# A change to a kernel

A Trainium2 kernel in raw Bass for eight cores. Each change is traced through the code before it is run; then its result is given, and at the end why.

## The inputs

From the reference program:

~~~python
D_MODEL = 1024
BATCH = 4
SEQ = 4096
DEPTH = 1
GRID_W = 64
NA_HEADS = 8
NA_HEAD_DIM = 64
NA_WIDTH = NA_HEADS * NA_HEAD_DIM
NA_WIN_ROWS = 8
NA_WIN_COLS = 16
F_GROUPS = 4
F_GROUP_DIM = 128
F_WIDTH = F_GROUPS * F_GROUP_DIM
MEM_TOKENS = 256
MEM_HEADS = 4
MEM_HEAD_DIM = 128
MEM_WIDTH = MEM_HEADS * MEM_HEAD_DIM
N_BRANCHES = 3
D_FF = 4 * D_MODEL
IN_WIDTH = 3 * NA_WIDTH + F_WIDTH + MEM_WIDTH + N_BRANCHES * D_MODEL
EPS = 1e-6
NEG_INF = -1e30
def setup_inputs(seed: int = 0) -> dict:
    key = jax.random.key(seed)
    ks = jax.random.split(key, 20)
    f32 = jnp.float32
    def w(k, shape, fan_in):
        return jax.random.normal(k, shape, f32) * (fan_in ** -0.5)
    def gain(k, n):
        return 1.0 + 0.02 * jax.random.normal(k, (n,), f32)
    return {
        "x": jax.random.normal(ks[0], (BATCH, SEQ, D_MODEL), f32),
        "mem": jax.random.normal(ks[1], (BATCH, MEM_TOKENS, D_MODEL), f32),
        "norm1_g": gain(ks[2], D_MODEL),
        "w_in": w(ks[3], (D_MODEL, IN_WIDTH), D_MODEL),
        "b_gate": 0.01 * jax.random.normal(ks[4], (N_BRANCHES * D_MODEL,), f32),
        "na_q_g": gain(ks[5], NA_HEAD_DIM),
        "na_k_g": gain(ks[6], NA_HEAD_DIM),
        "na_rpb": 0.1 * jax.random.normal(ks[7], (NA_HEADS, 2 * NA_WIN_ROWS - 1, 2 * NA_WIN_COLS - 1), f32),
        "w_na_o": w(ks[8], (NA_WIDTH, D_MODEL), NA_WIDTH),
        "w_f": w(ks[9], (F_WIDTH, D_MODEL), F_WIDTH),
        "mem_norm_g": gain(ks[10], D_MODEL),
        "w_mem_kv": w(ks[11], (D_MODEL, 2 * MEM_WIDTH), D_MODEL),
        "mem_q_g": gain(ks[12], MEM_HEAD_DIM),
        "mem_k_g": gain(ks[13], MEM_HEAD_DIM),
        "w_mem_o": w(ks[14], (MEM_WIDTH, D_MODEL), MEM_WIDTH),
        "w_out": w(ks[15], (D_MODEL, D_MODEL), D_MODEL),
        "norm2_g": gain(ks[16], D_MODEL),
        "w_ff1": w(ks[17], (D_MODEL, D_FF), D_MODEL),
        "w_ff2": w(ks[18], (D_FF, D_MODEL), D_FF),
    }
~~~

## The kernel

This version passes the check below. Parts that the changes do not touch are left out, as marked.

~~~python
from contextlib import ExitStack
import numpy as np
import ml_dtypes
import concourse.bass as bass
import concourse.mybir as mybir
from concourse.bass_utils import run_bass_kernel_spmd
F32 = mybir.dt.float32
BF16 = mybir.dt.bfloat16
AF = mybir.ActivationFunctionType
ALU = mybir.AluOpType
EPS = 1e-6
NEG = -1e30
D = 1024
# ... lines 14 to 21 left out
V_G1, V_G2, V_GM, V_BG, V_QG, V_KG, V_MQG, V_MKG = 0, 8, 16, 24, 48, 49, 50, 51
NVEC = 64
NBLK = 17
MEM_BLK = 5
def _mixed(*lists):
    return [it for its in zip(*lists) for it in its]
def _tb(kind, tb):
    return [(kind, tb, hp) for hp in range(4)]
def _vt(t0, n=4):
    return [("v", t, 0) for t in range(t0, t0 + n)]
ITEMS = (_vt(0) + _tb("k", 0) + _tb("q", 0) + _mixed(_vt(4), _tb("k", 1), _tb("q", 1))
# ... lines 33 to 35 left out
NORMED = [i for i, it in enumerate(ITEMS) if it[0] in ("k", "q", "mk")]
UNIT = {i: u for u, i in enumerate(NORMED)}
# ... lines 38 to 44 stand in the diff
def item_cols(it):
    return 256 if it[0] == "mk" or (it[0] == "k" and it[1] == 4) else 512
def blocks_needed(it):
    kind, a, b = it
    if kind in ("mk", "mv"):
        return MEM_BLK + 1
    last = a // 2 if kind == "v" else min(2 * a + 1, 8)
    return (last if last < MEM_BLK else last + 1) + 1
SB = [0]
for _n in range(64):
    SB.append(SB[-1] + (na_band(_n % 16)[1] + 1) // 2)
SCORE_BANKS, OUT_BANKS = (0, 1, 2, 7), (3, 4)
# ... lines 57 to 59 left out
KT_OFF, VA_OFF, QT_OFF = R1_OFF, R1_OFF + 9216, R1_OFF + 18576
KM_OFF, VM_OFF = R1_OFF + 26768, R1_OFF + 27792
W0 = R1_OFF + 28816
ARENA = W0 + 43008
def build():
    nc = bass.Bass("TRN2", target_bir_lowering=False)
    def dram(n, s, d, kind="ExternalInput"):
        return nc.dram_tensor(n, s, d, kind=kind).ap()
    xt_d = dram("xT", [16, 128, 2048], F32)
    memt_d = dram("memT", [128, 2048], F32)
    wqkv_d = dram("w_qkv", [3, 128, 8, 512], F32)
    wu_d = dram("w_u", [128, 8, 512], F32)
    wmq_d = dram("w_mq", [128, 8, 512], F32)
# ... lines 73 to 88 left out
    with st:
        def sb(n, s, d):
            return st.enter_context(nc.sbuf_tensor(n, s, d))
        def sem(n):
            return st.enter_context(nc.semaphore(n))
# ... lines 94 to 96 left out
        def regf(off, n):
            return ar[:, off:off + 2 * n].bitcast(F32)
        cst = sb("cst", [128, 4, 128], BF16)
        vec = sb("vec", [128, NVEC], F32)
# ... lines 101 to 103 left out
        ps = [st.enter_context(nc.psum_tensor("ps%d" % i, [128, 512], F32)) for i in range(8)]
        psb = [p[:].bitcast(BF16) for p in ps]
        ident, blk64, ones, row_dft = cst[:, 0, :], cst[:, 1, :], cst[:, 2, :], cst[:, 3, :]
        HT = reg(HT_OFF, 32768).rearrange("p (k t) -> p k t", k=8)
        KT = reg(KT_OFF, 9216).rearrange("p (h t) -> p h t", h=4)
        Va = reg(VA_OFF, NFR * 520).rearrange("p (f h e) -> p f h e", f=NFR, h=8)
        QT = reg(QT_OFF, 8192).rearrange("p (h t) -> p h t", h=4)
        kmT = reg(KM_OFF, 1024).rearrange("p (h t) -> p h t", h=4)
        vm = reg(VM_OFF, 1024).rearrange("p (c d) -> p c d", c=2)
# ... lines 113 to 119 left out
        wqkv = [reg(W0 + 30720 + 4096 * i, 4096).rearrange("p (k c) -> p k c", k=8) for i in range(3)]
# ... lines 121 to 127 left out
        nab = [reg(o, 3328).rearrange("p (c q) -> p c q", c=26) for o in (W0 + 26624, W0 + 15616)]
# ... lines 129 to 133 left out
        wmq = reg(QT_OFF, 4096).rearrange("p (k c) -> p k c", k=8)
        mtq = [regf(QT_OFF + 4096 + 1024 * i, 512) for i in range(3)]
        omT = reg(W0 + 8192, 8192).rearrange("p (k t) -> p k t", k=4)
        mqb = [reg(W0 + 24576 + 512 * i, 512) for i in range(2)]
        pt = [reg(W0 + 25600 + 512 * i, 512) for i in range(4)]
        msq = [reg(W0 + 27648 + 512 * i, 512) for i in range(2)]
        mtf = [regf(W0 + 28672 + 1024 * i, 512) for i in range(4)]
        Z = reg(W0 + 16384, 8192).rearrange("p (m t) -> p m t", m=4)
# ... lines 142 to 144 left out
        Wf2 = reg(R1_OFF + 8192, 4096).rearrange("p (m c) -> p m c", m=4)
        wf = reg(R1_OFF + 12288, 4096).rearrange("p (g c) -> p g c", g=4)
        cwf = reg(R1_OFF + 16384, 11 * 128).rearrange("p (n c) -> p n c", n=11)
        wout = reg(R1_OFF + 12288, 8192).rearrange("p (k c) -> p k c", k=8)
        tmpf = [regf(R1_OFF + 20480 + 1024 * i, 512) for i in range(6)]
        mT = upper
        x1 = [regf(W0 + 8192 * ((tb + 3) % 4), 4096).rearrange("p (k t) -> p k t", k=8) for tb in range(4)]
        nsq = [reg(R1_OFF + 8192 + 512 * i, 512) for i in range(4)]
        nrs = [regf(R1_OFF + 10240 + 1024 * i, 512) for i in range(2)]
        h2T = HT[:, :, 0:2048]
        ffw = [W0 + 32768, R1_OFF]
# ... lines 156 to 167 stand in the diff
        p_it, v_it = sem("p_it"), sem("v_it")
        f_sq, f_s, f_ln, f_ex = sem("f_sq"), sem("f_s"), sem("f_ln"), sem("f_ex")
        v_wu, g_qz, v_qz = sem("v_wu"), sem("g_qz"), sem("v_qz")
        d_nab, a_nab = [sem("d_nab%d" % i) for i in range(2)], sem("a_nab")
        p_s, a_e, v_pm, p_o = sem("p_s"), sem("a_e"), sem("v_pm"), sem("p_o")
        v_r, v_on, p_ot, a_ot = sem("v_r"), sem("v_on"), sem("p_ot"), sem("a_ot")
        p_u, v_u, p_x, a_x = sem("p_u"), sem("v_u"), sem("p_x"), sem("a_x")
        d_xo = [sem("d_xo%d" % i) for i in range(4)]
        d_xt, d_tab, p_z, az, vz = sem("d_xt"), sem("d_tab"), sem("p_z"), sem("a_z"), sem("v_z")
        d_wmq, p_mq, v_mq = sem("d_wmq"), sem("p_mq"), sem("v_mq")
# ... lines 178 to 184 stand in the diff
        p_x1, v_x1 = sem("p_x1"), sem("v_x1")
        n_sq, n_s, n_ln, n_rs, v_ht = sem("n_sq"), sem("n_s"), sem("n_ln"), sem("n_rs"), sem("v_ht")
        d_w1, d_w2 = [sem("d_w1_%d" % i) for i in range(2)], [sem("d_w2_%d" % i) for i in range(2)]
# ... lines 188 to 193 stand in the diff
                e.wait_ge(az, 2 * b + (1 if i == 0 else 2))
            else:
                e.wait_ge(vz, 3 * b + i)
        def sync_prog(e):
            e.dma_start(out=cst[:], in_=cst_d).then_inc(d_cst, 16)
# ... lines 199 to 211 stand in the diff
                e.wait_ge(a_x, i + 1)
                for c2 in range(2):
# ... lines 214 to 220 left out
            e.dma_start(out=cwf, in_=cwf_d).then_inc(d_cwf, 16)
# ... lines 222 to 229 left out
            for i in range(32):
                tb, d = i // 8, i % 8
                if d % 2 == 1 and i < 30:
                    e.wait_ge(v_f2, 7 * 32 + i + 1)
                    e.dma_start(out=y[tb, :, d - 1:d + 1, :], in_=x1[tb][:, d - 1:d + 1, :]).then_inc(d_y, 16)
                elif i >= 30:
                    e.wait_ge(v_f2, 7 * 32 + i + 1)
# ... lines 237 to 248 stand in the diff
            e.wait_ge(v_wu, 4)
            e.dma_start(out=wuf, in_=wu_d[:, 4:8, :]).then_inc(d_wu, 16)
            e.wait_ge(v_wu, 8)
            e.dma_start(out=nab[0], in_=nab_d[0]).then_inc(d_nab[0], 16)
# ... lines 253 to 256 left out
            for hp in range(1, 4):
                if hp == 1:
                    e.wait_ge(v_it, len(ITEMS))
                    e.wait_ge(v_h, 8 * NBLK)
# ... lines 261 to 269 stand in the diff
                e.dma_start(out=wg[dc], in_=wg_d[dc]).then_inc(d_wg[dc], 16)
            for i in range(16):
                e.wait_ge(m_cp, i + 1)
                if i >= 2:
                    e.wait_ge(m_s, i - 1)
                e.tensor_tensor(out=msq[i % 2], in0=mtq[i % 3], in1=mtq[i % 3], op=ALU.mult).then_inc(m_sq, 1)
# ... lines 276 to 278 left out
            e.wait_ge(p_wf, 8)
# ... lines 280 to 292 left out
        def wait_bank_read(e, g):
            grp, i = g // 48, g % 48
            if i < 16:
                e.wait_ge(a_rl, 16 * grp + i + 1)
# ... lines 297 to 303 stand in the diff
            def token_sums(n):
                out = ps[7][:, (n % 2) * 256:(n % 2) * 256 + 256]
# ... lines 306 to 311 left out
                for k in range(8):
                    if n == 0 and k == 4:
                        e.wait_ge(a_sq, 2)
                    ins = e.matmul(out, lhsT=ones, rhs=sq[n % 2][:, k * 256:(k + 1) * 256], start=(k == 0), stop=(k == 7))
                ins.then_inc(p_ss, 1)
            def head_sums(i):
                u, n = UNIT[i], item_cols(ITEMS[i])
                if u >= 2:
                    e.wait_ge(f_ln, u - 1)
                e.wait_ge(f_sq, u + 1)
                mat = ones if ITEMS[i][0] == "mk" else blk64
# ... lines 323 to 330 stand in the diff
                    e.wait_ge(v_h, 8 * blocks_needed(it))
# ... lines 332 to 341 stand in the diff
                        ins = e.matmul(out, lhsT=wkv[:, k, b * 128:(b + 1) * 128], rhs=hm[:, k, :], start=(k == 0), stop=(k == 7))
                    elif kind == "mv":
# ... lines 344 to 350 stand in the diff
            for i in range(len(ITEMS)):
                project(i)
                if i - 1 in UNIT:
                    head_sums(i - 1)
                if i in SUMS_AFTER:
                    token_sums(SUMS_AFTER[i])
            head_sums(len(ITEMS) - 1)
            def fourier_in(i, half):
                if half == 0 and i >= 2:
                    e.wait_ge(a_x, i - 1)
                for k in range(4 * half, 4 * half + 4):
                    ins = e.matmul(ps[5 + i % 2][:], lhsT=HT[:, k, i:4096:32], rhs=wu[:, k, :], start=(k == 0), stop=(k == 7))
# ... lines 363 to 367 left out
            def scores(n):
                hp, tl = n // 16, n % 16
# ... lines 370 to 372 left out
                for j in range(nb):
# ... lines 374 to 377 left out
                    ins = e.matmul(ps[SCORE_BANKS[use % 4]][:, (j % 2) * 256:(j % 2) * 256 + 256], lhsT=KT[:, hp, f * 128:(f + 1) * 128],
# ... lines 379 to 381 left out
            def outputs(n):
                hp, tl, par = n // 16, n % 16, n % 2
# ... lines 384 to 387 left out
                for hh in range(2):
                    for j in range(nb):
                        ins = e.matmul(ps[OUT_BANKS[par]][:, hh * 65:(hh + 1) * 65], lhsT=PTm[n % 3][:, j * 256 + hh * 128:j * 256 + (hh + 1) * 128],
                                       rhs=Va[:, b0 + j, 2 * hp + hh, :], start=(j == 0), stop=(j == nb - 1))
                ins.then_inc(p_o, 1)
            def turn_outputs(n):
                par = n % 2
                e.wait_ge(v_on, n + 1)
# ... lines 396 to 409 stand in the diff
            fourier_in(0, 0)
            fourier_in(0, 1)
            e.wait_ge(v_it, len(ITEMS))
            e.wait_ge(a_ln, NBLK)
            for s in range(68):
                if s < 64:
                    scores(s)
                if 2 <= s < 66:
# ... lines 418 to 441 stand in the diff
                        e.wait_ge(m_ln, u - 1)
                    e.wait_ge(m_sq, u + 1)
                    e.matmul(ps[(2, 7)[u % 2]][:], lhsT=ones, rhs=msq[u % 2], start=True, stop=True).then_inc(m_s, 1)
                if i >= 2:
                    if m >= 1:
                        e.wait_ge(v_mo, m)
# ... lines 448 to 504 stand in the diff
                            else:
                                att = oT if br == 0 else omT
                                ins = e.matmul(py[:], lhsT=wos[s][:, br // 2, k, :], rhs=att[:, k, tsl], start=(k == 0), stop=(k == 3))
                        ins.then_inc(p_y, 1)
            def norm_sums(w):
                tb, d = w // 8, w % 8
                if d == 0 and tb >= 2:
                    e.wait_ge(n_ln, tb - 1)
                elif w == 0:
                    e.wait_ge(a_g, 96)
# ... lines 515 to 521 stand in the diff
                if d == 0:
                    e.wait_ge(v_m, 5 * (29 + tb))
                if w >= 6:
                    e.wait_ge(v_x1, w - 5)
                elif w % 2 == 0:
                    e.wait_ge(a_g, 93 + w // 2)
# ... lines 528 to 534 stand in the diff
            for grp in range(8):
                s = grp % 2
                e.wait_ge(d_w1[s], 16 * (grp // 2 + 1))
                for i in range(16):
# ... lines 539 to 550 left out
                    for k in range(8):
                        ins = e.matmul(ff_bank(g)[:], lhsT=w1s[s][:, k, fc * 128:(fc + 1) * 128], rhs=h2T[:, k, tb * 512:(tb + 1) * 512], start=(k == 0), stop=(k == 7))
# ... lines 553 to 565 left out
        def scalar_prog(e):
            def token_squares(n):
                if n == 0:
                    e.wait_ge(d_xa, 16)
                    e.activation(out=sq[0][:, 0:1024], in_=xb[0][:, 0:1024], func=AF.Square).then_inc(a_sq, 1)
                    e.wait_ge(d_x[0], 16)
                    e.activation(out=sq[0][:, 1024:2048], in_=xb[0][:, 1024:2048], func=AF.Square).then_inc(a_sq, 1)
                    return
                e.wait_ge(d_x[n % 3], 16 * (n // 3 + 1))
                if n >= 2:
                    e.wait_ge(p_ss, n - 1)
                e.activation(out=sq[n % 2], in_=xb[n % 3], func=AF.Square).then_inc(a_sq, 1)
            def token_rstd(n):
                e.wait_ge(p_ss, n + 1)
                if n >= 2:
                    e.wait_ge(v_h, 8 * (n - 1))
                r = rs[n % 2]
                e.activation(out=r, in_=ps[7][:, (n % 2) * 256:(n % 2) * 256 + 256], func=AF.Ln, scale=1.0 / D, bias=EPS).then_inc(a_ln, 1)
                e.wait_ge(a_ln, n + 1)
                e.activation(out=r, in_=r, func=AF.Exp, scale=-0.5).then_inc(a_rs, 1)
            def head_squares(i):
# ... lines 587 to 590 left out
                e.activation(out=hsq[u % 2][:, :n], in_=ps[i % 5][:, :n], func=AF.Square).then_inc(f_sq, 1)
            def head_rstd(i):
                u, n = UNIT[i], item_cols(ITEMS[i])
# ... lines 594 to 596 left out
                if u >= 2:
                    e.wait_ge(v_it, NORMED[u - 2] + 1)
# ... lines 599 to 606 stand in the diff
                    head_squares(i)
# ... lines 608 to 622 stand in the diff
                    hp, tl, par = n // 16, n % 16, n % 2
                    e.wait_ge(p_ot, n + 1)
                    e.activation(out=oT[:, hp, tl * 128:(tl + 1) * 128], in_=psb[OUT_BANKS[par]][:, 512:640], func=AF.Copy).then_inc(a_ot, 1)
                if s < 64:
# ... lines 627 to 630 left out
                    for bi in range((nb + 1) // 2):
                        use = SB[n] + bi
                        ncol = min(512, (nb - 2 * bi) * 256)
                        e.wait_ge(p_s, use + 1)
                        e.activation(out=PTr[par][:, bi * 512:bi * 512 + ncol], in_=ps[SCORE_BANKS[use % 4]][:, 0:ncol], func=AF.Exp).then_inc(a_e, 1)
                if s % 2 == 1 and s // 2 < 32:
                    i = s // 2
                    e.wait_ge(p_x, i + 1)
# ... lines 639 to 646 stand in the diff
                    if m >= 2:
# ... lines 648 to 654 stand in the diff
                        e.wait_ge(v_mq, u - 1)
                    e.wait_ge(m_s, u + 1)
                    e.activation(out=t1, in_=ps[(2, 7)[u % 2]][:], func=AF.Ln, scale=1.0 / 128, bias=EPS).then_inc(m_ln, 1)
                    e.wait_ge(m_ln, u + 1)
                    e.activation(out=t1, in_=t1, func=AF.Exp, scale=-0.5).then_inc(m_ex, 1)
                if i >= 2:
                    t = mtf[2 + m % 2]
# ... lines 662 to 695 stand in the diff
                tb, d = w // 8, w % 8
                e.wait_ge(v_x1, w + 1)
                if w >= 4:
                    e.wait_ge(n_s, w - 3)
                e.activation(out=nsq[w % 4], in_=x1[tb][:, d, :], func=AF.Square).then_inc(n_sq, 1)
# ... lines 701 to 717 left out
        def column_copies(op, b, m, bank, np_, kw):
            pr = slice(0, np_ if np_ else 128)
            src = bank[pr, :].rearrange("p (w j) -> p w j", j=16)
            dst = Z[pr, m, :].rearrange("p (w c) -> p w c", c=64)
            if b:
                up = 57 - 8 * b
                for lo in (0, 8):
                    d0 = 8 * b if lo == 0 else up
                    yield op(out=dst[:, :, d0:d0 + 8], in_=src[:, :, lo:lo + 8], **kw)
                return
            yield op(out=dst[:, :, 0:8], in_=src[:, :, 0:8], **kw)
            yield op(out=dst[:, :, 57:64], in_=src[:, :, 8:15], **kw)
            yield op(out=dst[:, :, 32:33], in_=src[:, :, 15:16], **kw)
        def vector_prog(e):
            def token_scale(n):
# ... lines 733 to 735 left out
                for k in range(8):
                    dst = hm[:, k, :] if n == MEM_BLK else HT[:, k, 256 * b:256 * b + 256]
                    e.scalar_tensor_tensor(out=dst, in0=xb[n % 3][:, k * 256:(k + 1) * 256], scalar=vec[:, gcol + k:gcol + k + 1],
                                           in1=rs[n % 2], op0=ALU.mult, op1=ALU.mult).then_inc(v_h, 1)
            def take(i):
                kind, a, b = it = ITEMS[i]
# ... lines 742 to 747 left out
                if kind == "mv":
                    e.wait_ge(p_it, i + 1)
                    e.tensor_copy(out=vm[:, a, :], in_=src).then_inc(v_it, 1)
# ... lines 751 to 753 left out
                if kind == "mk":
                    dst, gain = kmT[:, b, :], vec[:, V_MKG:V_MKG + 1]
                elif kind == "k":
# ... lines 757 to 762 stand in the diff
            e.tensor_scalar(out=vec2[:, 0:1], in0=vec[:, V_QG:V_QG + 1], scalar1=0.125, scalar2=None, op0=ALU.mult).then_inc(v_vec2, 1)
            e.tensor_scalar(out=vec2[:, 1:2], in0=vec[:, V_MQG:V_MQG + 1], scalar1=float(128 ** -0.5), scalar2=None, op0=ALU.mult).then_inc(v_vec2, 1)
            e.wait_ge(v_vec2, 2)
            e.wait_ge(v_one, 1)
            def fold_wu(half):
                e.wait_ge(d_wu, 16 * (half + 1))
                w = wu[:, 4 * half:4 * half + 4, :]
                A, B = wuf[:, :, 0:256], wuf[:, :, 256:512]
                A4, B4 = A.rearrange("p k (g i) -> p k g i", g=4), B.rearrange("p k (g i) -> p k g i", g=4)
                e.tensor_tensor(out=w[:, :, 0:256], in0=A, in1=B, op=ALU.add).then_inc(v_wu, 1)
                e.tensor_tensor(out=w[:, :, 260:512].rearrange("p k (g i) -> p k g i", g=4), in0=A4[:, :, :, 1:64], in1=B4[:, :, :, 1:64], op=ALU.subtract).then_inc(v_wu, 1)
                e.wait_ge(v_wu, 4 * half + 1)
                e.tensor_copy(out=w[:, :, 0:256:64], in_=A[:, :, 0:256:64]).then_inc(v_wu, 1)
                e.tensor_copy(out=w[:, :, 256:260], in_=B[:, :, 0:256:64]).then_inc(v_wu, 1)
# ... lines 777 to 782 stand in the diff
                    take(i - 1)
                if i not in UNIT:
# ... lines 785 to 790 stand in the diff
                    e.wait_ge(g_qz, 1)
# ... lines 792 to 794 left out
            for s in range(67):
# ... lines 796 to 801 left out
                if s >= 3:
                    n = s - 3
                    par = n % 2
                    pov = ps[OUT_BANKS[par]][:, 0:130].rearrange("p (h e) -> p h e", h=2)
# ... lines 806 to 810 left out
                    e.tensor_tensor(out=onb[par][:].rearrange("p (h d) -> p h d", h=2), in0=pov[:, :, 0:64],
                                    in1=rc[:, 2 * par:2 * par + 2].unsqueeze(2).to_broadcast([128, 2, 64]), op=ALU.mult).then_inc(v_on, 1)
                if s < 64:
# ... lines 814 to 820 stand in the diff
                    e.tensor_tensor(out=PTm[n % 3][:, 0:nb * 256], in0=PTr[par][:, 0:nb * 256],
                                    in1=nab[hp % 2][:, 2 * voff:2 * (voff + nb), :].rearrange("p c q -> p (c q)"), op=ALU.mult).then_inc(v_pm, 1)
                    if tl == 4 and hp < 3:
                        if hp == 0:
                            e.wait_ge(g_qz, 2)
                        else:
# ... lines 827 to 844 stand in the diff
                    if u >= 2:
# ... lines 846 to 873 stand in the diff
                e.wait_ge(n_rs, tb + 1)
                e.scalar_tensor_tensor(out=h2T[:, d, tb * 512:(tb + 1) * 512], in0=x1[tb][:, d, :], scalar=vec[:, V_G2 + d:V_G2 + d + 1],
                                       in1=nrs[tb % 2], op0=ALU.mult, op1=ALU.mult).then_inc(v_ht, 1)
            for w in range(32):
                tb, d = w // 8, w % 8
# ... lines 879 to 885 stand in the diff
            for d in range(8):
                normed(3, d)
            for grp in range(8):
                for i in range(32):
# ... lines 890 to 894 left out
                    e.tensor_tensor(out=x1[tb][:, d, :], in0=ff_bank(g)[:], in1=x1[tb][:, d, :], op=ALU.add).then_inc(v_f2, 1)
# ... lines 896 to 1001 left out
    cols = np.concatenate([g * 128 + i for g in range(4)] + [g * 128 + np.where(i == 0, 64, 128 - i) for g in range(4)])
    w_gate = np.zeros((8, 128, 4096), np.float32)
    na_o, mem_o = _chunks(f(w_na_o)), _chunks(f(w_mem_o))
    for dc in range(8):
# ... lines 1006 to 1042 left out
~~~

## The check

Each version is built for the chip and then run in the instruction-level simulator with its race detector on. The run must end, and the outputs must be finite and agree with the reference within bounds. A version can fail by a data race, a semaphore race, a deadlock, NaN or inf, wrong values, a read of memory that it has not written, or a refusal by the build. The simulator fills memory that was never written with NaN and refuses most reads of bytes that still belong to an earlier tile.

## Change 1, to the kernel above

~~~diff
--- before.py
+++ after.py
@@ -38,7 +38,9 @@
 NU1 = len(NORMED)
 LAST_MEM = ITEMS.index(("mk", 0, 3))
 LAST_Q = ITEMS.index(("q", 3, 3))
-SUMS_AFTER = {1: 1, 5: 2, 9: 3, 15: 4, 17: 5, 21: 6, 24: 7, 27: 8, 30: 9, 33: 10, 36: 11, 39: 12, 42: 13, 45: 14, 48: 15, 51: 16}
+SUMS_AFTER = {1: 1, 7: 2, 10: 3, 15: 4, 17: 5, 21: 6, 24: 7, 27: 8, 30: 9, 33: 10, 36: 11, 39: 12, 42: 13, 45: 14, 48: 15, 51: 16}
+SQ_AFTER = {5: 2, 8: 3, 10: 4, **{i: n + 1 for i, n in SUMS_AFTER.items() if 4 <= n < NBLK - 1}}
+CAST_AFTER = {1: 1, 7: 2}
 WU_AFTER, QZ_AFTER = (36, 43), 56
 def h_block(n):
     return n if n < MEM_BLK else n - 1
@@ -156,12 +158,15 @@
         w1s = [reg(o, 4096).rearrange("p (k c) -> p k c", k=8) for o in ffw]
         w2s = [reg(o + 4096, 4096).rearrange("p (k c) -> p k c", k=4) for o in ffw]
         aTs = [upper[:, 4 * i:4 * i + 4, :] for i in range(2)]
+        WORDER = ((2, 0), (1, 1), (0, 0))
+        wst = [regf(o, 4096).rearrange("p (k c) -> p k c", k=8) for o in (W0 + 22528, QT_OFF)]
         def h_rows(k, r0, n):
             return HT[:, k, r0 * 64:(r0 + n) * 64]
         d_cst = sem("d_cst")
         d_x = [sem("d_x%d" % i) for i in range(3)]
         d_xa = sem("d_xa")
-        d_wqkv = [sem("d_wqkv%d" % i) for i in range(3)]
+        d_wa, d_wb = [sem("d_wa%d" % i) for i in range(3)], [sem("d_wb%d" % i) for i in range(3)]
+        v_cw, a_cw = sem("v_cw"), sem("a_cw")
         d_wkv, d_wu = sem("d_wkv"), sem("d_wu")
         v_vec2, v_one = sem("v_vec2"), sem("v_one")
         a_sq, p_ss, a_ln, a_rs, v_h = sem("a_sq"), sem("p_ss"), sem("a_ln"), sem("a_rs"), sem("v_h")
@@ -178,7 +183,7 @@
         m_cp, m_sq, m_s, m_ln, m_ex = sem("m_cp"), sem("m_sq"), sem("m_s"), sem("m_ln"), sem("m_ex")
         p_ms, a_me, p_mo, p_md = sem("p_ms"), sem("a_me"), sem("p_mo"), sem("p_md")
         a_ml, a_mx, v_mo = sem("a_ml"), sem("a_mx"), sem("v_mo")
-        d_wf, d_cwf, p_wf, a_wf = sem("d_wf"), sem("d_cwf"), sem("p_wf"), sem("a_wf")
+        d_wf, d_cwf, p_wf, v_wf = sem("d_wf"), sem("d_cwf"), sem("p_wf"), sem("v_wf")
         d_wg, d_wout = [sem("d_wg%d" % i) for i in range(2)], sem("d_wout")
         p_g, p_y, a_g, v_m = sem("p_g"), sem("p_y"), sem("a_g"), sem("v_m")
         d_xr = [sem("d_xr%d" % i) for i in range(4)]
@@ -188,6 +193,11 @@
         p_f1, a_rl, a_at, p_f2, v_f2, d_y = sem("p_f1"), sem("a_rl"), sem("a_at"), sem("p_f2"), sem("v_f2"), sem("d_y")
         FOLD = {0: [(0, 0), (1, 1)], 1: [(2, 2), (3, 3)], 2: [(0, 4), (1, 5), (2, 6), (3, 7)], 3: [(1, 8), (2, 9), (3, 10)]}
         ZUSE = [(0, 0, "a"), (1, 0, "v"), (2, 64, "v"), (2, 0, "v"), (3, 64, "a")]
+        def z_bank(q):
+            return ps[(q + 5) % 8]
+        BR = (0, 2, 1)
+        def gate_banks(idx):
+            return ps[(2 * idx + 1) % 8], ps[(2 * idx + 2) % 8]
         def z_taken(e, q):
             b, i = q // 5, q % 5
             if ZUSE[i][2] == "a":
@@ -199,13 +209,22 @@
             e.dma_start(out=vec[:], in_=vecs_d).then_inc(d_cst, 16)
             e.dma_start(out=xb[0][:, 0:1024], in_=xt_d[0][:, 0:1024]).then_inc(d_xa, 16)
             e.dma_start(out=xb[0][:, 1024:2048], in_=xt_d[0][:, 1024:2048]).then_inc(d_x[0], 16)
+            def load_w(n):
+                wi, stage = WORDER[n]
+                e.dma_start(out=wst[stage][:, 0:4, :], in_=wqkv_d[wi][:, 0:4, :]).then_inc(d_wa[wi], 16)
+                e.dma_start(out=wst[stage][:, 4:8, :], in_=wqkv_d[wi][:, 4:8, :]).then_inc(d_wb[wi], 16)
+            load_w(0)
             for n in range(1, NBLK):
-                if n == 2:
-                    e.wait_ge(d_wqkv[2], 16)
                 if n >= 3:
                     e.wait_ge(v_h, 8 * (n - 2))
                 src = memt_d if n == MEM_BLK else xt_d[h_block(n)]
                 e.dma_start(out=xb[n % 3], in_=src).then_inc(d_x[n % 3], 16)
+                if n == 1:
+                    load_w(1)
+                elif n == 2:
+                    e.wait_ge(v_cw, 1)
+                    e.wait_ge(a_cw, 1)
+                    load_w(2)
             e.wait_ge(p_it, len(ITEMS))
             e.dma_start(out=ftab, in_=tab_d).then_inc(d_tab, 16)
             for i in range(32):
@@ -237,12 +256,8 @@
                     e.dma_start(out=y[tb, :, d, :], in_=x1[tb][:, d, :]).then_inc(d_y, 16)
             e.wait_ge(d_y, 17 * 16)
         def gpsimd_prog(e):
-            e.dma_start(out=wqkv[2], in_=wqkv_d[2]).then_inc(d_wqkv[2], 16)
-            e.wait_ge(d_x[1], 16)
-            e.dma_start(out=wqkv[1], in_=wqkv_d[1]).then_inc(d_wqkv[1], 16)
-            e.wait_ge(d_x[2], 16)
-            e.dma_start(out=wqkv[0], in_=wqkv_d[0]).then_inc(d_wqkv[0], 16)
-            e.wait_ge(d_wqkv[0], 16)
+            e.wait_ge(v_cw, 3)
+            e.wait_ge(a_cw, 3)
             e.dma_start(out=wkv, in_=wview(w_mem_kv)).then_inc(d_wkv, 16)
             e.wait_ge(p_it, LAST_MEM + 1)
             e.dma_start(out=wuf, in_=wu_d[:, 0:4, :]).then_inc(d_wu, 16)
@@ -261,9 +276,8 @@
                 else:
                     e.wait_ge(v_pm, 16 * (hp - 1))
                 e.dma_start(out=nab[hp % 2], in_=nab_d[hp]).then_inc(d_nab[hp % 2], 16)
-                if hp == 2:
-                    e.wait_ge(v_qz, 8)
-                    e.dma_start(out=wmq, in_=wmq_d).then_inc(d_wmq, 16)
+            e.wait_ge(v_qz, 8)
+            e.dma_start(out=wmq, in_=wmq_d).then_inc(d_wmq, 16)
             e.wait_ge(p_o, 64)
             e.dma_start(out=wf, in_=w_f.rearrange("(g p) c -> p g c", p=128)).then_inc(d_wf, 16)
             for dc in range(2):
@@ -297,7 +311,11 @@
             else:
                 e.wait_ge(v_f2, 32 * grp + i - 16 + 1)
         def ff_bank(g):
-            return ps[(g + 2) % 8]
+            return ps[(g + 3) % 8]
+        def out_bank(w):
+            return ps[1 + w % 6]
+        def sums_bank(tb):
+            return ps[(7, 0)[tb % 2]]
         def merged_mul(idx):
             return (idx // 3) * 5 + (1, 2, 4)[idx % 3]
         def tensor_prog(e):
@@ -323,8 +341,8 @@
                 e.matmul(ps[5 + u % 2][:, :n], lhsT=mat, rhs=hsq[u % 2][:, :n], start=True, stop=True).then_inc(f_s, 1)
             def project(i):
                 kind, a, b = it = ITEMS[i]
-                n = item_cols(it)
-                out = ps[i % 5][:, :n]
+                cols = item_cols(it)
+                out = ps[i % 5][:, :cols]
                 if i >= 5:
                     e.wait_ge(v_it, i - 4)
                 if i > 0:
@@ -332,10 +350,15 @@
                 if kind in ("mk", "mv"):
                     e.wait_ge(d_wkv, 16)
                 else:
-                    e.wait_ge(d_wqkv["qkv".index(kind)], 16)
+                    n = "vkq".index(kind) + 1
+                    e.wait_ge(v_cw, n)
+                    if i > 0:
+                        e.wait_ge(a_cw, n)
                 for k in range(8):
                     if i == 0:
                         e.wait_ge(v_h, k + 1)
+                        if k == 4:
+                            e.wait_ge(a_cw, 1)
                     if kind == "v":
                         ins = e.matmul(out, lhsT=h_rows(k, 2 * a, 2), rhs=wqkv[2][:, k, :], start=(k == 0), stop=(k == 7))
                     elif kind == "mk":
@@ -344,7 +367,7 @@
                         ins = e.matmul(out, lhsT=hm[:, k, a * 128:(a + 1) * 128], rhs=wkv[:, k, 512:1024], start=(k == 0), stop=(k == 7))
                     else:
                         w = wqkv["qkv".index(kind)][:, k, b * 128:(b + 1) * 128]
-                        ins = e.matmul(out, lhsT=w, rhs=h_rows(k, 8 * a, n // 64), start=(k == 0), stop=(k == 7))
+                        ins = e.matmul(out, lhsT=w, rhs=h_rows(k, 8 * a, cols // 64), start=(k == 0), stop=(k == 7))
                 ins.then_inc(p_it, 1)
             e.wait_ge(d_cst, 32)
             token_sums(0)
@@ -396,14 +419,26 @@
                 e.transpose(out=psb[OUT_BANKS[par]][:, 512:640], in_=onb[par][:], identity=ident).then_inc(p_ot, 1)
             def query_projection(i):
                 h, tb = i // 4, i % 4
-                if i == 0:
-                    e.wait_ge(a_e, SB[64])
+                if i < 2:
+                    e.wait_ge(a_x, 31 + i)
                     e.wait_ge(d_wmq, 16)
-                if i >= 2:
+                else:
                     e.wait_ge(m_cp, i - 1)
                 for k in range(8):
-                    ins = e.matmul(ps[i % 2][:], lhsT=wmq[:, k, h * 128:(h + 1) * 128], rhs=h_rows(k, 8 * tb, 8), start=(k == 0), stop=(k == 7))
+                    ins = e.matmul(ps[5 + i % 2][:], lhsT=wmq[:, k, h * 128:(h + 1) * 128], rhs=h_rows(k, 8 * tb, 8), start=(k == 0), stop=(k == 7))
                 ins.then_inc(p_mq, 1)
+            def fold_wf(q):
+                m, half = q // 2, q % 2
+                if q == 0:
+                    e.wait_ge(d_wf, 16)
+                    e.wait_ge(d_cwf, 16)
+                if q < 2:
+                    e.wait_ge(m_cp, 15 + q)
+                else:
+                    e.wait_ge(v_wf, q - 1)
+                for n, (g, i) in enumerate(FOLD[m]):
+                    ins = e.matmul(ps[5 + q % 2][:], lhsT=cwf[:, i, :], rhs=wf[:, g, half * 512:(half + 1) * 512], start=(n == 0), stop=(n == len(FOLD[m]) - 1))
+                ins.then_inc(p_wf, 1)
             e.wait_ge(f_ln, NU1)
             e.wait_ge(v_h, 8 * NBLK)
             e.wait_ge(v_wu, 8)
@@ -418,24 +453,28 @@
                     outputs(s - 2)
                 if s < 62:
                     fourier_in((s + 2) // 2, s % 2)
-                if s in (64, 65):
-                    query_projection(s - 64)
+                if s in (62, 64):
+                    query_projection((s - 62) // 2)
                 if 3 <= s < 67:
                     turn_outputs(s - 3)
                 if s % 2 == 0 and s // 2 < 32:
                     row_transform(s // 2)
+            e.wait_ge(a_e, SB[64])
             e.wait_ge(a_ot, 64)
             e.wait_ge(a_x, 32)
             for i in range(18):
-                if 2 <= i < 16:
-                    query_projection(i)
                 m, h = i - 2, (i - 2) // 4
                 if i >= 2:
                     e.wait_ge(v_mq, m + 1)
                     if m >= 1:
                         e.wait_ge(a_me, 2 * m)
                     for c in range(2):
-                        e.matmul(ps[3 + c][:], lhsT=kmT[:, h, c * 128:(c + 1) * 128], rhs=mqb[m % 2], start=True, stop=True).then_inc(p_ms, 1)
+                        e.matmul(ps[c][:], lhsT=kmT[:, h, c * 128:(c + 1) * 128], rhs=mqb[m % 2], start=True, stop=True).then_inc(p_ms, 1)
+                if 2 <= i < 16:
+                    query_projection(i)
+                if i >= 16:
+                    for q in range(4 * (i - 16), 4 * (i - 16) + 4):
+                        fold_wf(q)
                 if 1 <= i < 17:
                     u = i - 1
                     if u >= 2:
@@ -448,57 +487,55 @@
                         e.wait_ge(a_ml, m)
                     for c in range(2):
                         e.wait_ge(a_me, 2 * m + c + 1)
-                        ins = e.matmul(ps[5][:], lhsT=vm[:, c, h * 128:(h + 1) * 128], rhs=pt[(2 * m + c) % 4], start=(c == 0), stop=(c == 1))
+                        ins = e.matmul(ps[3][:], lhsT=vm[:, c, h * 128:(h + 1) * 128], rhs=pt[(2 * m + c) % 4], start=(c == 0), stop=(c == 1))
                     ins.then_inc(p_mo, 1)
                     for c in range(2):
-                        ins = e.matmul(ps[6][:], lhsT=ones, rhs=pt[(2 * m + c) % 4], start=(c == 0), stop=(c == 1))
+                        ins = e.matmul(ps[4][:], lhsT=ones, rhs=pt[(2 * m + c) % 4], start=(c == 0), stop=(c == 1))
                     ins.then_inc(p_md, 1)
             e.wait_ge(d_tab, 16)
             e.wait_ge(d_xt, 32)
             for q in range(20):
                 b, (m, c0, _) = q // 5, ZUSE[q % 5]
                 if q == 0:
-                    e.wait_ge(m_cp, 16)
+                    e.wait_ge(v_wf, 8)
+                elif q == 2:
                     e.wait_ge(m_ln, 16)
                 elif q == 3:
                     e.wait_ge(a_me, 32)
-                elif q == 5:
+                elif q == 6:
                     e.wait_ge(v_mo, 16)
-                elif q == 6:
+                elif q == 7:
                     e.wait_ge(a_ml, 16)
                 if q >= 8:
                     z_taken(e, q - 8)
-                pos = ps[q % 8][:].rearrange("p (w j) -> p w j", j=16)
+                pos = z_bank(q)[:].rearrange("p (w j) -> p w j", j=16)
                 for jj in range(8):
                     out = pos[:, :, jj:16 - jj:15 - 2 * jj].rearrange("p w h -> p h w")
                     ins = e.matmul(out, lhsT=XT[:, 2 * b + jj // 4, jj % 4, m * 128:(m + 1) * 128],
                                    rhs=ftab[:, 8 * b + jj, c0:c0 + 64].rearrange("p (h w) -> p h w", h=2), start=True, stop=True)
                 ins.then_inc(p_z, 1)
-            e.wait_ge(d_wf, 16)
-            e.wait_ge(d_cwf, 16)
-            for q in range(8):
-                m, half = q // 2, q % 2
-                z_taken(e, 12 + q)
-                for n, (g, i) in enumerate(FOLD[m]):
-                    ins = e.matmul(ps[(12 + q) % 8][:], lhsT=cwf[:, i, :], rhs=wf[:, g, half * 512:(half + 1) * 512], start=(n == 0), stop=(n == len(FOLD[m]) - 1))
-                ins.then_inc(p_wf, 1)
             for dc in range(8):
                 s = dc % 2
                 e.wait_ge(d_wg[s], 16 * (dc // 2 + 1))
                 for tb in range(4):
                     tsl = slice(tb * 512, (tb + 1) * 512)
-                    for br in range(3):
-                        idx = (dc * 4 + tb) * 3 + br
-                        pg, py = ps[2 * idx % 8], ps[(2 * idx + 1) % 8]
+                    for pos, br in enumerate(BR):
+                        idx = (dc * 4 + tb) * 3 + pos
+                        pg, py = gate_banks(idx)
                         if idx >= 4:
                             e.wait_ge(a_g, idx - 3)
                         else:
-                            e.wait_ge(a_wf, 8)
+                            z_taken(e, 12 + 2 * idx)
                         for k in range(8):
                             ins = e.matmul(pg[:], lhsT=gws[s][:, br, k, :], rhs=h_rows(k, 8 * tb, 8), start=(k == 0), stop=(k == 7))
                         ins.then_inc(p_g, 1)
                         if idx >= 4:
                             e.wait_ge(v_m, merged_mul(idx - 4))
+                        else:
+                            z_taken(e, 13 + 2 * idx)
+                        if idx == 2:
+                            z_taken(e, 18)
+                            z_taken(e, 19)
                         for k in range(4):
                             if br == 1:
                                 ins = e.matmul(py[:], lhsT=Wf2[:, k, dc * 128:(dc + 1) * 128], rhs=Z[:, k, tsl], start=(k == 0), stop=(k == 3))
@@ -515,7 +552,7 @@
                 elif w == 8:
                     e.wait_ge(v_m, 160)
                 e.wait_ge(n_sq, w + 1)
-                e.matmul(ps[6 + tb % 2][:], lhsT=ones, rhs=nsq[w % 4], start=(d == 0), stop=(d == 7)).then_inc(n_s, 1)
+                e.matmul(sums_bank(tb)[:], lhsT=ones, rhs=nsq[w % 4], start=(d == 0), stop=(d == 7)).then_inc(n_s, 1)
             e.wait_ge(d_wout, 16)
             for w in range(32):
                 tb, d = w // 8, w % 8
@@ -528,7 +565,7 @@
                 else:
                     e.wait_ge(v_m, merged_mul(92 + w // 2))
                 for k in range(8):
-                    ins = e.matmul(ps[w % 6][:], lhsT=wout[:, k, d * 128:(d + 1) * 128], rhs=mT[:, k, tb * 512:(tb + 1) * 512], start=(k == 0), stop=(k == 7))
+                    ins = e.matmul(out_bank(w)[:], lhsT=wout[:, k, d * 128:(d + 1) * 128], rhs=mT[:, k, tb * 512:(tb + 1) * 512], start=(k == 0), stop=(k == 7))
                 ins.then_inc(p_x1, 1)
                 if w >= 2:
                     norm_sums(w - 2)
@@ -599,8 +636,13 @@
                 e.activation(out=t, in_=ps[5 + u % 2][:, :n], func=AF.Ln, scale=inv, bias=EPS).then_inc(f_ln, 1)
                 e.wait_ge(f_ln, u + 1)
                 e.activation(out=t, in_=t, func=AF.Exp, scale=-0.5).then_inc(f_ex, 1)
+            def cast_w(n):
+                wi, stage = WORDER[n]
+                e.wait_ge(d_wb[wi], 16)
+                e.activation(out=wqkv[wi][:, 4:8, :], in_=wst[stage][:, 4:8, :], func=AF.Copy).then_inc(a_cw, 1)
             token_squares(0)
             token_rstd(0)
+            cast_w(0)
             token_squares(1)
             for i in range(len(ITEMS)):
                 if i in UNIT:
@@ -608,15 +650,19 @@
                 if i - 1 in UNIT:
                     head_rstd(i - 1)
                 if i in SUMS_AFTER:
-                    n = SUMS_AFTER[i]
-                    token_rstd(n)
-                    if n + 1 < NBLK:
-                        token_squares(n + 1)
+                    token_rstd(SUMS_AFTER[i])
+                if i in CAST_AFTER:
+                    cast_w(CAST_AFTER[i])
+                if i in SQ_AFTER:
+                    token_squares(SQ_AFTER[i])
             head_rstd(len(ITEMS) - 1)
-            def bias_exp(hp):
-                e.wait_ge(d_nab[hp % 2], 16 * (hp // 2 + 1))
-                e.activation(out=nab[hp % 2], in_=nab[hp % 2], func=AF.Exp).then_inc(a_nab, 1)
-            bias_exp(0)
+            def bias_exp(hp, piece):
+                if piece == 0:
+                    e.wait_ge(d_nab[hp % 2], 16 * (hp // 2 + 1))
+                c = slice(*((0, 7), (7, 14), (14, 20), (20, 26))[piece])
+                e.activation(out=nab[hp % 2][:, c, :], in_=nab[hp % 2][:, c, :], func=AF.Exp).then_inc(a_nab, 1)
+            for piece in range(4):
+                bias_exp(0, piece)
             for s in range(68):
                 if s >= 4:
                     n = s - 4
@@ -639,8 +685,8 @@
                     if i >= 4:
                         e.wait_ge(d_xo[i % 4], 32 * (i // 4))
                     e.activation(out=Xr[i % 4], in_=ps[5 + i % 2][:], func=AF.Copy).then_inc(a_x, 1)
-                if s in (8, 28, 44):
-                    bias_exp({8: 1, 28: 2, 44: 3}[s])
+                if s // 16 < 3 and s % 16 >= 12:
+                    bias_exp(s // 16 + 1, s % 16 - 12)
             for i in range(1, 18):
                 m, u = i - 2, i - 1
                 if i >= 2:
@@ -648,7 +694,7 @@
                         e.wait_ge(p_md, m - 1)
                     for c in range(2):
                         e.wait_ge(p_ms, 2 * m + c + 1)
-                        e.activation(out=pt[(2 * m + c) % 4], in_=ps[3 + c][:], func=AF.Exp).then_inc(a_me, 1)
+                        e.activation(out=pt[(2 * m + c) % 4], in_=ps[c][:], func=AF.Exp).then_inc(a_me, 1)
                 if i < 17:
                     t1 = mtf[u % 2]
                     if u >= 2:
@@ -662,34 +708,30 @@
                     if m >= 2:
                         e.wait_ge(v_mo, m - 1)
                     e.wait_ge(p_md, m + 1)
-                    e.activation(out=t, in_=ps[6][:], func=AF.Ln).then_inc(a_ml, 1)
+                    e.activation(out=t, in_=ps[4][:], func=AF.Ln).then_inc(a_ml, 1)
                     e.wait_ge(a_ml, m + 1)
                     e.activation(out=t, in_=t, func=AF.Exp, scale=-1.0).then_inc(a_mx, 1)
             for b in range(4):
                 for i, m in ((0, 0), (4, 3)):
                     q = 5 * b + i
                     e.wait_ge(p_z, q + 1)
-                    for ins in column_copies(e.activation, b, m, ps[q % 8], 0, dict(func=AF.Copy)):
+                    for ins in column_copies(e.activation, b, m, z_bank(q), 0, dict(func=AF.Copy)):
                         pass
                     ins.then_inc(az, 1)
-            for q in range(8):
-                m, half = q // 2, q % 2
-                e.wait_ge(p_wf, q + 1)
-                e.activation(out=Wf2[:, m, half * 512:(half + 1) * 512], in_=ps[(12 + q) % 8][:], func=AF.Copy).then_inc(a_wf, 1)
             for idx in range(96):
-                setn, br = idx // 3, idx % 3
+                setn, pos = idx // 3, idx % 3
                 dc = setn // 4
-                bcol = V_BG + br * 8 + dc
+                bcol = V_BG + BR[pos] * 8 + dc
                 if setn >= 2:
                     e.wait_ge(v_m, 5 * (setn - 1))
                 e.wait_ge(p_g, idx + 1)
-                e.activation(out=tmpf[3 * (setn % 2) + br], in_=ps[2 * idx % 8][:], func=AF.Sigmoid, bias=vec[:, bcol:bcol + 1]).then_inc(a_g, 1)
+                e.activation(out=tmpf[3 * (setn % 2) + pos], in_=gate_banks(idx)[0][:], func=AF.Sigmoid, bias=vec[:, bcol:bcol + 1]).then_inc(a_g, 1)
             def norm_rstd(tb):
                 r = nrs[tb % 2]
                 if tb >= 2:
                     e.wait_ge(v_ht, 8 * (tb - 1))
                 e.wait_ge(n_s, 8 * tb + 8)
-                e.activation(out=r, in_=ps[6 + tb % 2][:], func=AF.Ln, scale=1.0 / D, bias=EPS).then_inc(n_ln, 1)
+                e.activation(out=r, in_=sums_bank(tb)[:], func=AF.Ln, scale=1.0 / D, bias=EPS).then_inc(n_ln, 1)
                 e.wait_ge(n_ln, tb + 1)
                 e.activation(out=r, in_=r, func=AF.Exp, scale=-0.5).then_inc(n_rs, 1)
             for w in range(32):
@@ -757,6 +799,9 @@
                     dst, gain = KT[:, b, a * 512:a * 512 + n], vec[:, V_KG:V_KG + 1]
                 else:
                     dst, gain = QT[:, b, a * 512:a * 512 + n], vec2[:, 0:1]
+                if it == ("q", 0, 0):
+                    e.wait_ge(v_cw, 2)
+                    e.wait_ge(a_cw, 2)
                 e.scalar_tensor_tensor(out=dst, in0=src, scalar=gain, in1=tf[u % 2][:, :n], op0=ALU.mult, op1=ALU.mult).then_inc(v_it, 1)
             e.memset(Va[:, :, :, 64:65], 1.0).then_inc(v_one, 1)
             e.wait_ge(d_cst, 32)
@@ -777,6 +822,11 @@
             def copy_queries(hp):
                 for hh, pr in enumerate((H0, H1)):
                     e.tensor_copy(out=qzz[hp % 2][pr, :, hh, :], in_=QT[pr, hp, :].rearrange("p (t q) -> p t q", t=16)).then_inc(v_qz, 1)
+            def cast_w(n):
+                wi, stage = WORDER[n]
+                e.wait_ge(d_wa[wi], 16)
+                e.tensor_copy(out=wqkv[wi][:, 0:4, :], in_=wst[stage][:, 0:4, :]).then_inc(v_cw, 1)
+            cast_w(0)
             token_scale(0)
             for i in range(len(ITEMS)):
                 if i - 1 in UNIT:
@@ -785,6 +835,8 @@
                     take(i)
                 if i in SUMS_AFTER:
                     token_scale(SUMS_AFTER[i])
+                if i in CAST_AFTER:
+                    cast_w(CAST_AFTER[i])
                 if i in WU_AFTER:
                     fold_wu(WU_AFTER.index(i))
                 if i == QZ_AFTER:
@@ -814,7 +866,7 @@
                     n, hp, tl, par = s, s // 16, s % 16, s % 2
                     b0, nb, voff = na_band(tl)
                     if tl == 0:
-                        e.wait_ge(a_nab, hp + 1)
+                        e.wait_ge(a_nab, 4 * hp + 4)
                     e.wait_ge(a_e, SB[n + 1])
                     if n >= 3:
                         e.wait_ge(p_o, n - 2)
@@ -827,18 +879,18 @@
                             e.wait_ge(p_s, SB[16 * hp])
                         copy_queries(hp + 1)
             for i in range(19):
+                if i >= 3:
+                    m = i - 3
+                    h, tb = m // 4, m % 4
+                    e.wait_ge(p_mo, m + 1)
+                    e.wait_ge(a_mx, m + 1)
+                    e.tensor_tensor(out=omT[:, h, tb * 512:(tb + 1) * 512], in0=ps[3][:], in1=mtf[2 + m % 2], op=ALU.mult).then_inc(v_mo, 1)
                 if i < 16:
                     e.wait_ge(p_mq, i + 1)
                     if i >= 3:
                         e.wait_ge(m_sq, i - 2)
                         e.wait_ge(v_mq, i - 2)
-                    e.tensor_copy(out=mtq[i % 3], in_=ps[i % 2][:]).then_inc(m_cp, 1)
-                if i >= 3:
-                    m = i - 3
-                    h, tb = m // 4, m % 4
-                    e.wait_ge(p_mo, m + 1)
-                    e.wait_ge(a_mx, m + 1)
-                    e.tensor_tensor(out=omT[:, h, tb * 512:(tb + 1) * 512], in0=ps[5][:], in1=mtf[2 + m % 2], op=ALU.mult).then_inc(v_mo, 1)
+                    e.tensor_copy(out=mtq[i % 3], in_=ps[5 + i % 2][:]).then_inc(m_cp, 1)
                 if 1 <= i < 17:
                     u = i - 1
                     e.wait_ge(m_ex, u + 1)
@@ -846,28 +898,33 @@
                         e.wait_ge(p_ms, 2 * (u - 1))
                     e.wait_ge(m_cp, u + 1)
                     e.scalar_tensor_tensor(out=mqb[u % 2], in0=mtq[u % 3], scalar=vec2[:, 1:2], in1=mtf[u % 2], op0=ALU.mult, op1=ALU.mult).then_inc(v_mq, 1)
+                if 16 <= i < 18:
+                    for q in range(4 * (i - 16), 4 * (i - 16) + 4):
+                        m, half = q // 2, q % 2
+                        e.wait_ge(p_wf, q + 1)
+                        e.tensor_copy(out=Wf2[:, m, half * 512:(half + 1) * 512], in_=ps[5 + q % 2][:]).then_inc(v_wf, 1)
             for b in range(4):
                 for i, m, np_ in ((1, 1, 0), (2, 2, 0), (3, 2, 4)):
                     q = 5 * b + i
                     e.wait_ge(p_z, q + 1)
                     if i == 3:
                         e.wait_ge(vz, 3 * b + 2)
-                    for ins in column_copies(e.tensor_copy, b, m, ps[q % 8], np_, {}):
+                    for ins in column_copies(e.tensor_copy, b, m, z_bank(q), np_, {}):
                         pass
                     ins.then_inc(vz, 1)
             done = 0
             for idx in range(96):
-                setn, br = idx // 3, idx % 3
+                setn, pos = idx // 3, idx % 3
                 dc, tb = setn // 4, setn % 4
-                acc, sg = tmpf[3 * (setn % 2)], tmpf[3 * (setn % 2) + br]
+                acc, sg = tmpf[3 * (setn % 2)], tmpf[3 * (setn % 2) + pos]
                 e.wait_ge(a_g, idx + 1)
                 e.wait_ge(p_y, idx + 1)
-                e.tensor_tensor(out=sg, in0=sg, in1=ps[(2 * idx + 1) % 8][:], op=ALU.mult).then_inc(v_m, 1)
+                e.tensor_tensor(out=sg, in0=sg, in1=gate_banks(idx)[1][:], op=ALU.mult).then_inc(v_m, 1)
                 done += 1
-                if br == 0:
+                if pos == 0:
                     continue
                 e.wait_ge(v_m, done)
-                dst = acc if br == 1 else mT[:, dc, tb * 512:(tb + 1) * 512]
+                dst = acc if pos == 1 else mT[:, dc, tb * 512:(tb + 1) * 512]
                 e.tensor_tensor(out=dst, in0=acc, in1=sg, op=ALU.add).then_inc(v_m, 1)
                 done += 1
             def normed(tb, d):
@@ -879,7 +936,7 @@
                 if d == 0:
                     e.wait_ge(d_xr[tb], 32)
                 e.wait_ge(p_x1, w + 1)
-                e.tensor_tensor(out=x1[tb][:, d, :], in0=ps[w % 6][:], in1=x1[tb][:, d, :], op=ALU.add).then_inc(v_x1, 1)
+                e.tensor_tensor(out=x1[tb][:, d, :], in0=out_bank(w)[:], in1=x1[tb][:, d, :], op=ALU.add).then_inc(v_x1, 1)
                 if tb >= 1 and d >= 4:
                     normed(tb - 1, 2 * d - 8)
                     normed(tb - 1, 2 * d - 7)
~~~

### Trace

1. Hunks in order.
- Tables: `SUMS_AFTER` keys 5 and 9 become 7 and 10; `SQ_AFTER` and `CAST_AFTER` are new.
- Views and semaphores: `WORDER`, `wst` (two fp32 stages, at W0+22528 and QT_OFF), `d_wa`/`d_wb`, `v_cw`/`a_cw`; `a_wf` becomes `v_wf`; `z_bank`, `BR` and `gate_banks` are new.
- Sync and gpsimd: fp32 weights go through the stages from the sync queue; `wkv` waits on `v_cw`/`a_cw` 3; `wmq` loads after the hp loop.
- Banks: `ff_bank`, `out_bank` and `sums_bank` are renumbered.
- Tensor: `project` waits on the casts; query projections move to banks 5/6 at s=62 and 64; `fold_wf` moves into the memory loop; memory banks become 0, 1, 3, 4; gate order is 0, 2, 1.
- Scalar: half casts, squares reordered, `bias_exp` in four pieces.
- Vector: half casts, a guard on the first write of QT, the memory loop reordered, and `Wf2` copies there.

2. Weight staging. `regf(o, 4096)` covers 8192 bf16 columns. Stage 0 is W0+22528 to W0+30720, ending where `wqkv[0]` starts. Stage 1 is exactly QT's 8192. `load_w(0)` fills stage 0 with V, `load_w(1)` stage 1 with K, and `load_w(2)` reuses stage 0 for Q after `v_cw` 1 and `a_cw` 1, so both halves of V have been read. Each of the six DMAs has its own semaphore, waited to 16. Source and stage are both fp32, so HWDGE performs no cast, which the Trainium skill's DMA page reserves to GpSimd. The addresses of `xb`, `sq`, `hsq`, `wuf` and `wkv` are left out, so an early overlap with them cannot be judged here.

3. Does each projection wait for its own weights? `n = "vkq".index(kind) + 1` gives v 1, k 2, q 3, the order of WORDER. Item 0 reads k=0..3 after `v_cw` 1 and k=4 after `a_cw` 1. Item 4 (first k) needs 2, cast after i=1. Item 8 (first q) needs 3, cast after i=7. The vector engine at i=7 does take(6), token_scale(2), cast_w(2), none of which needs project(8). QT is first written by ("q",0,0), which waits for `v_cw` 2 and `a_cw` 2. That covers stage 1.

4. Token blocks. v4 is item 12 and needs 3 blocks; block 2 is scaled after i=7. Item 13 (k, tb=1) needs 4 blocks; block 3 is scaled after i=10. Squares run as 1 before the loop, 2 after i=5, 3 after 8, 4 after 10, 5 after 15, and on to 16 after 48. token_squares(4) waits `p_ss` 3, from token_sums(2) after tensor item 7, and `d_x[1]` 32, whose load waits for `v_h` 16. Nothing circular appears there.

5. Query projections at s=62 and 64. Projection 0 writes bank 5 after `a_x` 31, when fourier block 30 has left that bank; scalar does that at s=61, needing `p_x` 31 from tensor s=60. Projection 1 writes bank 6 after `a_x` 32, from scalar s=63, needing row_transform(31) issued at tensor s=62. `wmq` waits for `v_qz` 8, reached at vector s=36. These are satisfiable.

6. Bank reuse in the memory loop. Banks 0, 1, 2 and 7 were score banks: `wait_ge(a_e, SB[64])`. Banks 3 and 4 were output banks: `a_ot` 64. Projections from i=2 on wait `m_cp` i-1, so the copy two earlier has finished. No bank is taken early.

7. Does the reordered memory loop progress? At tensor i=2, `v_mq` 1 comes from vector i=1 through `m_ex` 1, from m_s 1 issued at tensor i=1. query_projection(2) needs only `m_cp` 1. At i=3, `v_mq` 2 needs m_s 2, issued at tensor i=2. The p_mo matmul of m=1 needs `v_mo` 1, which vector i=3 now does before waiting `p_mq` 4. A middle trip, i=9: scores wait `v_mq` 8, from vector i=8 and m_s 8 of tensor i=8. The trips up to 15 advance.

8. Trip i=16, where the fold enters. Tensor issues, in this order: scores for m=14 after `v_mq` 15; no projection; `for q in range(4 * (i - 16), ...)`, which is fold_wf(0) to fold_wf(3); then, under `1 <= i < 17`, the sums matmul for u=15 that makes m_s 16. Question: can all four folds finish before that matmul?
- fold_wf(0) waits `d_wf`, `d_cwf` and `m_cp` 15; fold_wf(1) waits `m_cp` 16. Vector made both copies by i=15, so these go.
- fold_wf(2) executes `e.wait_ge(v_wf, q - 1)`, that is `v_wf` >= 1.

9. Who raises `v_wf`? Only vector's `tensor_copy(out=Wf2[...]).then_inc(v_wf, 1)`, first at its i=16, at the end of the trip. Before it on the same queue, under `1 <= i < 17`, stands u=15: `e.wait_ge(m_ex, u + 1)`, that is `m_ex` >= 16. `m_ex` rises once per u, on scalar only. Its 16th increment follows `e.wait_ge(m_s, u + 1)`, that is m_s >= 16. m_s rises only at tensor's sums matmul, and its 16th increment is the one queued behind fold_wf(2).

10. Is there another way round? The PE reorder window in the Trainium skill pulls only LDWEIGHTS ahead; matmuls stay in program order, and the vector and scalar queues are strict FIFO. `v_wf` starts at 0 and has no other incrementer. At the block point m_s is 15 and `m_ex` at most 15. Vector i=16 first does v_mo for m=13, whose `p_mo` 14 and `a_mx` 14 come from trips 15, so vector does arrive at the wait for `m_ex` 16 and stays there. The cycle is tensor (`v_wf` 1) to vector (`m_ex` 16) to scalar (m_s 16) to tensor. The double-buffered banks 5/6 let only two folds pass before the copies are needed, while four are queued ahead of the sums. The cycle is independent of timing.

11. Remaining places, briefly. `z_bank(q)` starts at banks 5 and 6 after `v_wf` 8, bank 7 at q=2 after `m_ln` 16, banks 0 and 1 after `a_me` 32, bank 3 at q=6 after `v_mo` 16, bank 4 at q=7 after `a_ml` 16. Bank 2 at q=5 follows `m_ln` 16. gate_banks(0) are banks 1 and 2, held by z uses 12 and 13: matches `z_taken(e, 12 + 2 * idx)`. `bias_exp` gives four increments per hp, and vector waits `4 * hp + 4`. `merged_mul` goes by position, consistent with `BR`. These lie partly beyond the block and show no fault.

12. Weighing. One fault stands out, and it occurs on every schedule: in trip 16 tensor waits for a copy that vector can make only after tensor's own later matmul. Nothing printed before that point shows a race or a read of unwritten bytes; the hidden addresses of step 2 leave a small doubt. The forecast is a deadlock in the memory attention loop.

Verdict before the run: it deadlocks (chance of passing: 3 in 100).

### Result

The version deadlocked.

~~~text
DeadlockException: Deadlock detected!
simulate(): machine quiescent with 5 timeline(s) still parked — deadlock:
  Core 0: ACT waits for PE, PE waits for DVE, DVE waits for ACT.
  Core 0: ACT is stuck at I-8917 (EventSemaphore, just before kernel.py:703): m_s (Sem160) is 15 and must be >= 16. PE I-3157 (Matmult, kernel.py:483) would add 1, but comes 8 instructions after I-3149, where PE is stuck.
  Core 0: PE is stuck at I-3149 (EventSemaphore, just before kernel.py:440): v_wf (Sem173) is 0 and must be >= 1. DVE I-11076 (TensorCopy, kernel.py:905) would add 1, but comes 5 instructions after I-11071, where DVE is stuck; 7 more instructions would add to it.
  Core 0: DVE is stuck at I-11071 (EventSemaphore, just before kernel.py:900): m_ex (Sem162) is 15 and must be >= 16. ACT I-8920 (Activation, kernel.py:705) would add 1, but comes 3 instructions after I-8917, where ACT is stuck.
  Core 0: PL is stuck at I-12498 (EventSemaphore, just before kernel.py:291): p_z (Sem152) is 0 and must be >= 20. PE I-3206 (Matmult, kernel.py:514) would add 1, but comes 57 instructions after I-3149, where PE is stuck; 19 more instructions would add to it.
  Core 0: SP is stuck at I-12688 (EventSemaphore, just before kernel.py:243): v_mo (Sem169) is 14 and must be >= 16. DVE I-11085 (TensorTensor, kernel.py:887) would add 1, but comes 14 instructions after I-11071, where DVE is stuck; 1 more instruction would add to it.
~~~

## Trying a fix

Steps 8 to 10 found this cycle. PE waits at line 440 for `v_wf` 1, DVE at 900 for `m_ex` 16, ACT before 703 for `m_s` 16, which PE's line 483 supplies. That sums matmul can precede the folds; more banks are not needed.

~~~diff
--- before.py
+++ after.py
@@ -473,7 +473,4 @@
                 if 2 <= i < 16:
                     query_projection(i)
-                if i >= 16:
-                    for q in range(4 * (i - 16), 4 * (i - 16) + 4):
-                        fold_wf(q)
                 if 1 <= i < 17:
                     u = i - 1
@@ -482,4 +479,7 @@
                     e.wait_ge(m_sq, u + 1)
                     e.matmul(ps[(2, 7)[u % 2]][:], lhsT=ones, rhs=msq[u % 2], start=True, stop=True).then_inc(m_s, 1)
+                if i >= 16:
+                    for q in range(4 * (i - 16), 4 * (i - 16) + 4):
+                        fold_wf(q)
                 if i >= 2:
                     if m >= 1:
~~~

With `m_s` 16 issued first, `m_ex` 16 and `v_mq` 16 follow, and vector copies folds 0 to 3. In trip 17, folds 4 and 5 need earlier copies; fold 6 needs vector past `p_mo` 15 and `a_mx` 15, both supplied by trip 16. Counts and banks stay unchanged. The remaining risk is `Wf2` being written before the z matmuls, should a left-out view share its bytes. The printed later waits look consistent, so a pass is likely. Chance of passing: 86 in 100.

The patched version passed the check.

The pass confirms that the order of the `m_s` matmul and the folds was the fault, and that no later one fails this check; the patched version was not run on a chip. It cures the cycle without a new wait. Given up is fold work queued ahead of the `m_sq` 16 wait. The forecast's risk over `Wf2` rested on left-out views; the run reported nothing there. By the printed lines, moving vector's `Wf2` copies ahead of its wait for `m_ex` 16 would break the cycle too (not run).

## Why change 1 failed

The deciding rule is that a queued wait blocks everything after it on its engine, which the message shows for each stuck engine. The PSUM page of the Trainium skill adds that matmuls start and complete in program order.

Before the change the folds came after the memory loop and the z matmuls, and scalar made the copies, so no `m_s` matmul stood behind a fold.

A chip would hang too, since no schedule satisfies the waits (not run).

The trace in hindsight. The forecast before the first run was right, by the real cause, and steps 8 to 10 decided it. `v_mo` 14 in the message agrees with step 10. Step 2 left the early overlap of the stages with `xb`, `sq`, `hsq`, `wuf` and `wkv` open, because those addresses are left out; the failing run got past that stage with no race reported, and the patched version leaves it unchanged and passes. The bank moves of step 11 pass in the patched version as well, for the simulator only.

To carry over. When work is moved into a loop spread over several in-order queues, follow each new wait to its incrementer and check that no wait ahead of that incrementer needs something queued behind the new wait. With two banks, and each producer taking a whole bank, only two producers can go before a consumer has to run.
